# FFN-norm column mean on split f32r operands, and last-layer query projections narrowed to the tail tokens

A Trainium2 kernel in raw Bass, reviewed for correctness before it was run.

## The reference

~~~python
import jax, jax.numpy as jnp
from jax import lax
import numpy as np
D_MODEL = 1024
BATCH = 1
SEQ = 512
DEPTH = 2
CHUNK = 64
N_META = 16
WINDOW = 128
WINDOW_CHUNKS = WINDOW // CHUNK
HEAD_DIM = 64
ATTN_WIDTH = D_MODEL // 2
N_Q_HEADS = ATTN_WIDTH // HEAD_DIM
N_KV_HEADS = max(1, N_Q_HEADS // 4)
GQA_GROUP = N_Q_HEADS // N_KV_HEADS
KV_WIDTH = N_KV_HEADS * HEAD_DIM
ROPE_THETA = 10000.0
POOL_WIDTH = D_MODEL - ATTN_WIDTH
POOL_SIZES = (2, 4, 8, 16)
N_POOL_GROUPS = len(POOL_SIZES)
POOL_GROUP = POOL_WIDTH // N_POOL_GROUPS
IN_WIDTH = ATTN_WIDTH + 2 * KV_WIDTH + POOL_WIDTH
MIX_WIDTH = ATTN_WIDTH + POOL_WIDTH
D_FF = ((8 * D_MODEL // 3 + 127) // 128) * 128
CONV_WIDTH = 3
EPS = 1e-6
NEG_INF = -1e30
kernel_name = "hymba_swa_sink_pool_convffn"
def rms_norm(x, g):
    xf = x.astype(jnp.float32)
    y = xf * lax.rsqrt(jnp.mean(xf * xf, axis=-1, keepdims=True) + EPS)
    return (y * g.astype(jnp.float32)).astype(x.dtype)
def rope_tables(length):
    inv = 1.0 / (ROPE_THETA ** (jnp.arange(0, HEAD_DIM, 2, dtype=jnp.float32) / HEAD_DIM))
    ang = jnp.arange(length, dtype=jnp.float32)[:, None] * inv[None, :]
    return jnp.cos(ang), jnp.sin(ang)
def apply_rope(x, cos, sin):
    xf = x.astype(jnp.float32)
    x1, x2 = jnp.split(xf, 2, axis=-1)
    c = cos[None, :, None, :]
    s = sin[None, :, None, :]
    return jnp.concatenate([x1 * c - x2 * s, x2 * c + x1 * s], axis=-1).astype(x.dtype)
def sink_softmax(s, sink):
    sk = sink.astype(jnp.float32)[..., None]
    m = jnp.maximum(jnp.max(s, axis=-1, keepdims=True), sk)
    p = jnp.exp(s - m)
    return p / (jnp.sum(p, axis=-1, keepdims=True) + jnp.exp(sk - m))
def window_stack(t, n_chunks):
    tp = jnp.pad(t, ((0, 0), (WINDOW_CHUNKS - 1, 0), (0, 0), (0, 0), (0, 0)))
    return jnp.concatenate([tp[:, i:i + n_chunks] for i in range(WINDOW_CHUNKS)], axis=2)
def sliding_sink_attention(q, k, v, sinks):
    B, L = q.shape[:2]
    nc = (L - N_META) // CHUNK
    sk = sinks.reshape(N_KV_HEADS, GQA_GROUP)
    km, vm = k[:, :N_META], v[:, :N_META]
    qm = q[:, :N_META].reshape(B, N_META, N_KV_HEADS, GQA_GROUP, HEAD_DIM)
    s_m = jnp.einsum('bqkgd,bmkd->bqkgm', qm, km, preferred_element_type=jnp.float32)
    p_m = sink_softmax(s_m, sk).astype(v.dtype)
    o_m = jnp.einsum('bqkgm,bmkd->bqkgd', p_m, vm).reshape(B, N_META, N_Q_HEADS * HEAD_DIM)
    qr = q[:, N_META:].reshape(B, nc, CHUNK, N_KV_HEADS, GQA_GROUP, HEAD_DIM)
    kr = k[:, N_META:].reshape(B, nc, CHUNK, N_KV_HEADS, HEAD_DIM)
    vr = v[:, N_META:].reshape(B, nc, CHUNK, N_KV_HEADS, HEAD_DIM)
    kw = window_stack(kr, nc)
    vw = window_stack(vr, nc)
    s_meta = jnp.einsum('bcqkgd,bmkd->bcqkgm', qr, km, preferred_element_type=jnp.float32)
    s_win = jnp.einsum('bcqkgd,bcnkd->bcqkgn', qr, kw, preferred_element_type=jnp.float32)
    chunk_idx = jnp.arange(nc)[:, None]
    back = jnp.repeat(jnp.arange(WINDOW_CHUNKS - 1, -1, -1), CHUNK)[None, :]
    valid = (chunk_idx - back) >= 0
    s_win = jnp.where(valid[None, :, None, None, None, :], s_win, NEG_INF)
    p = sink_softmax(jnp.concatenate([s_meta, s_win], axis=-1), sk).astype(v.dtype)
    o_r = (jnp.einsum('bcqkgm,bmkd->bcqkgd', p[..., :N_META], vm)
           + jnp.einsum('bcqkgn,bcnkd->bcqkgd', p[..., N_META:], vw))
    o_r = o_r.reshape(B, nc * CHUNK, N_Q_HEADS * HEAD_DIM)
    return jnp.concatenate([o_m, o_r], axis=1)
def multiscale_pool(u, w_pool, scale):
    B, L = u.shape[:2]
    uf = u.astype(jnp.float32).reshape(B, L, N_POOL_GROUPS, POOL_GROUP)
    cs = jnp.cumsum(uf, axis=1)
    t = jnp.arange(L)
    outs = []
    for gi, w in enumerate(POOL_SIZES):
        c = cs[:, :, gi]
        prev = jnp.pad(c, ((0, 0), (w, 0), (0, 0)))[:, :L]
        cnt = jnp.minimum(t + 1, w).astype(jnp.float32)[None, :, None]
        outs.append((c - prev) / cnt - uf[:, :, gi])
    pooled = jnp.stack(outs, axis=2).astype(u.dtype)
    y = jnp.einsum('blgc,gcd->blgd', pooled, w_pool).reshape(B, L, POOL_WIDTH)
    return y * scale
def causal_dwconv(h, w, b):
    L = h.shape[1]
    hp = jnp.pad(h, ((0, 0), (CONV_WIDTH - 1, 0), (0, 0)))
    y = b
    for i in range(CONV_WIDTH):
        y = y + hp[:, i:i + L] * w[i]
    return y
def setup_inputs(seed: int = 0) -> dict:
    key = jax.random.key(seed)
    ks = jax.random.split(key, 17)
    def nrm(k, shape, scale):
        return scale * jax.random.normal(k, shape, jnp.float32)
    return {
        "x": nrm(ks[0], (BATCH, SEQ, D_MODEL), 1.0),
        "meta_tokens": nrm(ks[1], (N_META, D_MODEL), 1.0),
        "attn_norm_g": 1.0 + nrm(ks[2], (DEPTH, D_MODEL), 0.02),
        "w_in": nrm(ks[3], (DEPTH, D_MODEL, IN_WIDTH), D_MODEL ** -0.5),
        "q_norm_g": 1.0 + nrm(ks[4], (DEPTH, HEAD_DIM), 0.02),
        "k_norm_g": 1.0 + nrm(ks[5], (DEPTH, HEAD_DIM), 0.02),
        "sinks": nrm(ks[6], (DEPTH, N_Q_HEADS), 0.5),
        "w_pool": nrm(ks[7], (DEPTH, N_POOL_GROUPS, POOL_GROUP, POOL_GROUP), POOL_GROUP ** -0.5),
        "pool_scale": 1.0 + nrm(ks[8], (DEPTH, POOL_WIDTH), 0.02),
        "w_out": nrm(ks[9], (DEPTH, MIX_WIDTH, D_MODEL), MIX_WIDTH ** -0.5),
        "ffn_norm_g": 1.0 + nrm(ks[10], (DEPTH, D_MODEL), 0.02),
        "w_gate": nrm(ks[11], (DEPTH, D_MODEL, D_FF), D_MODEL ** -0.5),
        "w_up": nrm(ks[12], (DEPTH, D_MODEL, D_FF), D_MODEL ** -0.5),
        "conv_w": nrm(ks[13], (DEPTH, CONV_WIDTH, D_FF), CONV_WIDTH ** -0.5),
        "conv_b": nrm(ks[14], (DEPTH, D_FF), 0.01),
        "w_down": nrm(ks[15], (DEPTH, D_FF, D_MODEL), D_FF ** -0.5),
    }
def reference(x, meta_tokens, attn_norm_g, w_in, q_norm_g, k_norm_g, sinks, w_pool,
              pool_scale, w_out, ffn_norm_g, w_gate, w_up, conv_w, conv_b, w_down):
    B = x.shape[0]
    meta = jnp.broadcast_to(meta_tokens.astype(x.dtype)[None], (B, N_META, x.shape[-1]))
    h = jnp.concatenate([meta, x], axis=1)
    L = h.shape[1]
    cos, sin = rope_tables(L)
    q_scale = HEAD_DIM ** -0.5
    splits = [ATTN_WIDTH, ATTN_WIDTH + KV_WIDTH, ATTN_WIDTH + 2 * KV_WIDTH]
    for l in range(DEPTH):
        xn = rms_norm(h, attn_norm_g[l])
        proj = xn @ w_in[l]
        q, k, v, u = jnp.split(proj, splits, axis=-1)
        q = q.reshape(B, L, N_Q_HEADS, HEAD_DIM)
        k = k.reshape(B, L, N_KV_HEADS, HEAD_DIM)
        v = v.reshape(B, L, N_KV_HEADS, HEAD_DIM)
        q = apply_rope(rms_norm(q, q_norm_g[l]), cos, sin) * q_scale
        k = apply_rope(rms_norm(k, k_norm_g[l]), cos, sin)
        attn = sliding_sink_attention(q, k, v, sinks[l])
        pool = multiscale_pool(u, w_pool[l], pool_scale[l])
        h = h + jnp.concatenate([attn, pool], axis=-1) @ w_out[l]
        xn = rms_norm(h, ffn_norm_g[l])
        g = causal_dwconv(xn @ w_gate[l], conv_w[l], conv_b[l])
        h = h + (jax.nn.gelu(g, approximate=False) * (xn @ w_up[l])) @ w_down[l]
    return h[:, N_META:]
_drawn_inputs = setup_inputs
def setup_inputs(seed=0):
    import zlib
    import numpy as np
    out = dict(_drawn_inputs(seed))
    spreads = {}
    factors = {'attn_norm_g': 3.397,
     'q_norm_g': 8.0,
     'k_norm_g': 8.0,
     'sinks': 8.0,
     'pool_scale': 3.806,
     'ffn_norm_g': 2.938,
     'conv_b': 8.0}
    for name, (base, spread) in spreads.items():
        noise = np.random.default_rng([zlib.crc32(name.encode()), seed]).standard_normal(out[name].shape)
        drawn = base * np.exp(spread * noise) if base else spread * noise
        out[name] = __import__('jax').numpy.asarray(drawn.astype(out[name].dtype))
    for name, factor in factors.items():
        out[name] = (out[name] * factor).astype(out[name].dtype)
    return out
~~~

## The kernel before

This version passed the check below.

Parts that the change does not touch are left out, as marked.

~~~python
import concourse.bass as bass
from concourse import mybir
from contextlib import ExitStack
D_MODEL, SEQ, DEPTH = 1024, 512, 2
CHUNK, N_META, HEAD_DIM = 64, 16, 64
N_Q_HEADS, N_KV_HEADS = 8, 2
ATTN_WIDTH = N_Q_HEADS * HEAD_DIM
KV_WIDTH = N_KV_HEADS * HEAD_DIM
POOL_WIDTH = D_MODEL - ATTN_WIDTH
POOL_SIZES = (2, 4, 8, 16)
IN_WIDTH = ATTN_WIDTH + 2 * KV_WIDTH + POOL_WIDTH
D_FF = ((8 * D_MODEL // 3 + 127) // 128) * 128
EPS = 1e-6
ROPE_THETA = 10000.0
P = 128
L = N_META + SEQ
HALF = L // 2
TAIL0 = N_META - 4
TAIL_HALF = (L - TAIL0) // 2
KT = D_MODEL // P
FT = D_FF // P
FI = FT // 2
UC = 2 * P
PAD = max(POOL_SIZES)
NCH = SEQ // CHUNK
NB = NCH + 1
NKEY = N_META + 2 * CHUNK
NWIN = NCH - 1
META_ROWS = P // 4
U_KV, U_Q, U_U23, U_U01, U_POOL, U_OUT = 0, 1, 3, 4, 5, 6
U_FFN = U_OUT + D_MODEL // UC
CHUNKS = [(0, 4), (4, 8), (8, FI)]
PLAN = [("plain", u) for u in range(U_FFN)]
# ... lines 34 to 36 left out
UNITS = len(PLAN)
UNIT_OF = {item: u for u, item in enumerate(PLAN)}
DOWNS = 8
REST0, REST1 = CHUNKS[2]
PRODUCTS = {"P1": (0, 0, (0, 0), ((0, 0),)), "P2": (0, 1, (0, 1), ((0, 0),)), "P3": (2, 2, (1, 0), ((0, 1),)),
            "P4": (3, 6, (1, 1), ((1, 0),)), "P5": (1, 3, (1, 0), ((1, 1),)), "P6": (1, 4, (0, 0), ((0, 1),)),
            "P7": (2, 5, (0, 0), ((1, 0), (1, 1)))}
W_OF = {"P1": ("ext", 0), "P2": ("ext", 1), "P4": ("ext", 2), "P5": ("base", 0), "P6": ("base", 1), "P3": ("base", 2),
        "P7": ("base", 3)}
ORDER = ("P1", "P5", "P2", "P6", "P3", "P4", "P7")
FIRST_ORDER = ("P1", "P2", "P5", "P4", "P6", "P3", "P7")
R_AG, R_FG, R_PS, R_CW = 0, KT, 2 * KT, 2 * KT + 4
R_CB = R_CW + 3 * FT
R_QG, R_KG = R_CB + FT, R_CB + FT + 1
NPAR = R_KG + 1
C_ID, C_BLK, C_ONE, C_CNT, C_COS, C_SIN = 0, P, 2 * P, 3 * P, 3 * P + 4 * PAD, 3 * P + 4 * PAD + L
NCONST = C_SIN + L
FILL = [("u2a", KT), ("u2b", KT), ("u1a", KT), ("m3a", 1), ("m3b", 1), ("u1b", KT), ("u0a", KT), ("u0b", KT), ("m2a",
        1), ("m2b", 1), ("m1a", 1), ("m1b", 1), ("m0a", 1), ("m0b", 1)]
FILL_ROWS = [(name, k) for name, rows in FILL for k in range(rows)]
OUT_PARTS = [(0, (7, 6), (0, 1)), (0, (0, 1, 2, 3), (0,)), (1, (7, 6), (0, 1)), (1, (0, 1, 2, 3), (0,)), (0, (5,), (0, 1)),
             (1, (5,), (0, 1)), (0, (4,), (0, 1)), (1, (4,), (0, 1)), (0, (0, 1, 2, 3), (1,)), (1, (0, 1, 2, 3), (1,))]
class Psum:
    PROLOGUE = [2, 2, 1, 1, 1, 1]
# ... lines 61 to 81 left out
def build_trunk(nc, x, meta_tokens, attn_norm_g, w_in, q_norm_g, k_norm_g, sinks, w_pool, pool_scale,
                w_out, ffn_norm_g, w_gate, w_up, conv_w, conv_b, w_down, const, out):
    f32, f32r = mybir.dt.float32, mybir.dt.float32r
    ALU, ACT, AX = mybir.AluOpType, mybir.ActivationFunctionType, mybir.AxisListType
    ps = Psum()
    with ExitStack() as ctx:
        def sb(stack, name, shape, dt=f32):
            return stack.enter_context(nc.sbuf_tensor(name, shape, dt))
        def sem(name):
            return ctx.enter_context(nc.semaphore(name))
# ... lines 92 to 99 left out
        block_mean = cst[:, C_BLK:C_BLK + P]
        all_mean = cst[:, C_ONE:C_ONE + P]
        pool_fix = cst[:, C_CNT:C_CNT + 4 * PAD].rearrange("p (g t) -> p g t", g=4)
        cos, sin = cst[:, C_COS:C_COS + L], cst[:, C_SIN:C_SIN + L]
        rinv = sb(ctx, "rinv", [P, L])
        sumsq = sb(ctx, "sumsq", [P, L])
        sq = sb(ctx, "sq", [P, 2, L])
        q_sin, q_cos = sq[:, 0], sq[:, 1]
        ms_work = sb(ctx, "ms_work", [P, L])
        par_all = sb(ctx, "par_all", [P, DEPTH, NPAR])
        sink_all = sb(ctx, "sink_all", [P, DEPTH, 4])
        eps = sb(ctx, "eps", [P, 1])
        log_eps = sb(ctx, "log_eps", [P, 1])
        with ExitStack() as sc:
            q_rot = sb(sc, "q_rot", [P, N_KV_HEADS, NB, 2 * CHUNK])
            k_dup = sb(sc, "k_dup", [P, N_KV_HEADS, L])
            v_T = sb(sc, "v_T", [P, L])
            v_win = sb(sc, "v_win", [P, NWIN, P])
            v_meta = sb(sc, "v_meta", [P, N_KV_HEADS, P])
            u_sb = sb(sc, "u_sb", [P, 2, PAD + L])
            run_a = sb(sc, "run_a", [P, PAD + L])
            run_b = sb(sc, "run_b", [P, PAD + L])
            pooled = sb(sc, "pooled", [P, 2, L])
            pool_hi = sb(sc, "pool_hi", [P, 2, L], f32r)
            pool_lo = sb(sc, "pool_lo", [P, 2, L], f32r)
# ... lines 125 to 138 left out
            nm = sb(sc, "nm", [P, 2, 4])
            sink_arg = sb(sc, "sink_arg", [P, 2, 4])
            sink_exp = sb(sc, "sink_exp", [P, 2, 4])
            row_sum = sb(sc, "row_sum", [P, 2, 4])
            den = sb(sc, "den", [P, 2, 4])
            rden = sb(sc, "rden", [P, 2, 4])
        with ExitStack() as sc:
            m_op = [sb(sc, f"m_op_{n}", [P, 7, 4, HALF], f32r) for n in ("hi", "lo")]
            with ExitStack() as sd:
                w_ext = [[sb(sd, f"w_ext_{n}{s}", [P, 3, 4, P], f32r) for n in ("hi", "lo")] for s in range(2)]
                w_sum = sb(sd, "w_sum", [P, 4, 4, P])
                work = sb(sd, "work", [P, 4, L])
                up, conv = [work[:, c] for c in range(2)], [work[:, 2 + c] for c in range(2)]
                gate = [sb(sd, f"gate{c}", [P, 2 + L]) for c in range(2)]
            y_out = sb(sc, "y_out", [P, SEQ // P, D_MODEL])
        w_base = [[w[s][:].rearrange("p k c -> p (k c)").rearrange("p (o k c) -> p o k c", o=4, k=4)
                   for w in (w_hi, w_lo)] for s in range(2)]
        m_rest = [m[:].rearrange("p o k t -> p (o k t)")[:, 0:KT * L].rearrange("p (k t) -> p k t", k=KT) for m in m_op]
        m_sum = work[:, 2:4].rearrange("p a t -> p (a t)").rearrange("p (o t) -> p o t", o=4)
        with ExitStack() as sc:
            x_in = sb(sc, "x_in", [P, SEQ // P, D_MODEL])
            meta_in = sb(sc, "meta_in", [N_META, D_MODEL])
            par_in = sb(sc, "par_in", [NPAR, DEPTH, P])
            sink_in = sb(sc, "sink_in", [P, DEPTH, 2, 2])
        slot = [ctx.enter_context(nc.psum_tensor(f"slot{s}", [P, 2, 512], f32)) for s in range(4)]
        area = {4: slot[3][:, 1, 0:HALF], 5: slot[2][:, 1, 0:HALF]}
        meta_T = slot[3][:, 0, 4 * CHUNK:4 * CHUNK + P]
        def halves(s):
            return slot[s][:, :, 0:HALF]
        def tok(ap):
            return ap.rearrange("p (a t) -> p a t", a=2)
        def tail_halves(s):
            return slot[s][:, :, 0:TAIL_HALF]
        x_loaded = [sem(f"x_loaded{t}") for t in range(SEQ // P)]
# ... lines 173 to 185 left out
        evac = [sem(f"evac{s}") for s in range(6)]
        eps_ready, ones_ready = sem("eps_ready"), sem("ones_ready")
        h_copied = sem("h_copied")
        gain_loaded = sem("gain_loaded")
        xhi_first, xlo_first = sem("xhi_first"), sem("xlo_first")
        q0hi_split, q0lo_split = sem("q0hi_split"), sem("q0lo_split")
        prep_ready = sem("prep_ready")
        qk_loaded = sem("qk_loaded")
        kraw_loaded, khi_split, klo_split = sem("kraw_loaded"), sem("khi_split"), sem("klo_split")
        xhi_ready, xlo_ready = sem("xhi_ready"), sem("xlo_ready")
        sq_ready = sem("sq_ready")
        sq_added = sem("sq_added")
        run_ready = sem("run_ready")
        pooled_ready = sem("pooled_ready")
        phi_ready, plo_ready = sem("phi_ready"), sem("plo_ready")
        headsq_ready = sem("headsq_ready")
        headn_ready = sem("headn_ready")
        qtab_ready = sem("qtab_ready")
        sine_ready = sem("sine_ready")
        rots_ready = sem("rots_ready")
        q_ready = sem("q_ready")
        rotc_ready = sem("rotc_ready")
        k_ready = sem("k_ready")
        kwin_ready = sem("kwin_ready")
        sink_ready = sem("sink_ready")
# ... lines 211 to 227 left out
        X_SLOT, X_FILL = (2, 3, 0, 1), (1, 1, 2, 1)
        ROTATED = ["q0", "k", "q1", "q2", "q3"]
        GROUPS = (3, 2, 1, 0)
        HALF_TILES = [(g, half) for g in GROUPS[1:] for half in range(2)]
# ... lines 232 to 338 left out
        def operand_lo(dve, l, unit, n):
            d = down_turn(l, unit)
            dve.wait_ge(opnd_hi[n], d + 1)
            (dst, src), (hi, _) = operand(unit, n, 1), operand(unit, n, 0)
            nc.vector.tensor_tensor(dst, src, hi.bitcast(f32), ALU.subtract).then_inc(opnd_lo[n], 1)
        def norm_added(l, norm, k):
            return sq_added, (l * 2 + norm) * (KT - 1) + k
        def blocks(weights):
            return weights.rearrange("(k p) c -> p k c", p=P)
        BLOCKS = [(0, N_META), (N_META, N_META + CHUNK)] + [(N_META + c * CHUNK, NKEY) for c in range(1, NCH)]
# ... lines 349 to 413 left out
        def _(pe):
            def open_slot(name, l, turn=0):
                s = ps.slot(name)
                pe.wait_ge(evac[s], ps.before(name, l, turn))
                return s
            def dense(s, ws, col, rows, a_hi, a_lo, first=True, last=True, ready=None, part=None, real=False, tail=False):
                if real:
                    dst = [(slice(N_META, L), slot[s][:, 0, 0:SEQ])]
# ... lines 422 to 439 left out
            def turned(t, tiles, dst):
                for n, k in enumerate(tiles):
                    ins = nc.tensor.transpose(dst[:, n * P:(n + 1) * P], h[:, k, N_META + t * P:N_META + (t + 1) * P], ident)
                return ins
            def column_mean(name, l, weights, src, semaphore, count):
                s = open_slot(name, l)
                pe.wait_ge(semaphore, count)
# ... lines 447 to 467 left out
            def token_tile(t):
# ... lines 469 to 475 left out
                ins.then_inc(filled[s], 1)
            def first_rows(s, col, half, k0, k1, passes, ready=None):
                for k in range(k0, k1):
                    for n in passes:
                        w, a = ((w_hi, x_hi), (w_hi, x_lo), (w_lo, x_hi))[n]
                        if ready is not None and n == 1:
                            pe.wait_ge(ready, k + 1)
                        ins = nc.tensor.matmul(slot[s][:, half, 0:HALF], w[0][:, k, col:col + P],
                                               a[:, k, half * HALF:(half + 1) * HALF],
# ... lines 485 to 519 left out
            ins.then_inc(filled[s_k], 1)
            first_rows(s_v, P, 1, 0, KT, (0, 1, 2)).then_inc(filled[s_v], 1)
            pe.wait_ge(const_loaded, 16)
            eight = [(k, k) for k in range(KT)]
            for l in range(DEPTH):
                def project(name, unit, ready=None):
                    c = int(name in ("v", "u3", "q1", "q3"))
                    s = open_slot(name, l)
                    if l == 0 and name == "q0":
                        pe.wait_ge(q0lo_split, 1)
                    elif c == 0 or name == "u3" or (l == 0 and name == "q1"):
                        pe.wait_ge(lo_split[unit % 2], slot_turn(l, unit) + 2)
                    if name == "q0":
                        dense(s, unit % 2, c * P, eight[0:3], x_hi, x_lo, last=False)
                        column_mean("attn_norm", l, all_mean, sumsq, sq_added, l * (2 * (KT - 1)) + (KT - 1))
                        dense(s, unit % 2, c * P, eight[3:], x_hi, x_lo, first=False).then_inc(filled[s], 1)
                        return
                    dense(s, unit % 2, c * P, eight, x_hi, x_lo, ready=ready).then_inc(filled[s], 1)
                def q_means(kv, b0, b1):
                    s = ps.slot(f"qn{kv}")
                    if b0 == 0:
                        open_slot(f"qn{kv}", l)
                        pe.wait_ge(headsq_ready, l * 5 + (2 * kv + 3))
                    for b in range(b0, b1):
                        ins = nc.tensor.matmul(slot[s][:, 0, 2 * b:2 * b + 2], head_sq[:, b, :],
                                               cst[:, C_BLK:C_BLK + P:HEAD_DIM], start=True, stop=True)
                    if b1 == NB:
                        ins.then_inc(filled[s], 1)
                if l > 0:
                    s = open_slot("k", l)
                    pe.wait_ge(lo_split[U_KV % 2], slot_turn(l, U_KV) + 2)
                    dense(s, U_KV % 2, 0, eight[0:6], x_hi, x_lo, last=False,
                          ready=lambda k: pe.wait_ge(xlo_ready, l * (2 * KT) + (k + 1)))
                    sv = open_slot("v", l)
                    for part in (0, 1):
                        if part == 1:
                            dense(sv, U_KV % 2, P, eight[0:2], x_hi, x_lo, last=False)
                        for k in (6, 7):
                            pe.wait_ge((xhi_ready, xlo_ready)[part], l * (2 * KT) + (k + 1))
                            for w, a in (((w_hi, x_hi), (w_lo, x_hi)), ((w_hi, x_lo),))[part]:
                                for half in range(2):
                                    ins = nc.tensor.matmul(slot[s][:, half, 0:HALF], w[U_KV % 2][:, k, 0:P],
                                                           a[:, k, half * HALF:(half + 1) * HALF],
                                                           start=False, stop=part == 1 and k == KT - 1)
                    ins.then_inc(filled[s], 1)
                    dense(sv, U_KV % 2, P, eight[2:], x_hi, x_lo, first=False).then_inc(filled[sv], 1)
                project("q0", U_Q)
                s, ahead = open_slot("q1", l), 3 if l == 0 else 1
                if l == 0:
                    pe.wait_ge(lo_split[U_Q % 2], slot_turn(l, U_Q) + 2)
                dense(s, U_Q % 2, P, eight[0:ahead], x_hi, x_lo, last=False)
                s = open_slot("v_T", l)
                pe.wait_ge(evac[ps.slot("v")], ps.before("v", l) + 1)
                flat = slot[s][:].rearrange("p a t -> p (a t)")
                for w in range(NWIN):
                    t0 = N_META + w * CHUNK
                    nc.tensor.transpose(flat[:, w * P:(w + 1) * P], v_T[:, t0:t0 + P], ident)
                nc.tensor.transpose(flat[0:N_META, NWIN * P:(NWIN + 1) * P], v_T[:, 0:N_META], ident)\
                  .then_inc(filled[s], 1)
                k_squares = head_sq[:].rearrange("p b q -> p (b q)")[:, 0:L]
                column_mean("k_sq", l, block_mean, k_squares, headsq_ready, l * 5 + 1)
                dense(ps.slot("q1"), U_Q % 2, P, eight[ahead:], x_hi, x_lo, first=False).then_inc(filled[ps.slot("q1")], 1)
                project("q2", U_Q + 1)
                project("q3", U_Q + 1)
                def u3_rows(a, b):
                    s = ps.slot("u3")
                    if a == 0:
                        open_slot("u3", l)
                        pe.wait_ge(lo_split[U_U23 % 2], slot_turn(l, U_U23) + 2)
                    ins = dense(s, U_U23 % 2, P, eight[a:b], x_hi, x_lo, first=a == 0, last=b == KT)
                    if b == KT:
                        ins.then_inc(filled[s], 1)
                def fill(a, b):
                    for n in range(a, b):
# ... lines 594 to 766 left out
                for t in range(2, KT):
# ... lines 768 to 771 left out
                    if t % 2 == 0:
                        pe.wait_ge(lo_split[unit % 2], slot_turn(l, unit) + 2)
                    dense(s, unit % 2, (t % 2) * P, rows, mix_hi, mix_lo, tail=l + 1 == DEPTH).then_inc(filled[s], 1)
                def mlp_tiles(i):
                    for n, name in enumerate(("gate0", "gate1", "up0", "up1")):
                        unit = UNIT_OF[name[:-1], i]
                        if not is_plain(unit - 2):
                            pe.wait_ge(h_added, 8 * (down_turn(l, unit - 2) + 1))
                        s = open_slot(name, l, i)
                        if n % 2 == 0:
                            pe.wait_ge(lo_split[unit % 2], slot_turn(l, unit) + 2)
                        first = n == 0 and i == 0
                        dense(s, unit % 2, (n % 2) * P, eight, x_hi, x_lo,
                              ready=(lambda k: pe.wait_ge(xlo_ready, l * (2 * KT) + (KT + k + 1))) if first else None,
                              real=n >= 2 and l + 1 == DEPTH,
                              tail=n < 2 and l + 1 == DEPTH).then_inc(filled[s], 1)
                        if first:
                            column_mean("ffn_norm", l, all_mean, sumsq, sq_added,
                                        l * (2 * (KT - 1)) + 2 * (KT - 1))
                width = half_tokens(l)[0]
                def product(name, unit, kks, first, last, passes=((0, 0), (0, 1), (1, 0))):
                    d, s = down_turn(l, unit), unit % 2
                    op, m, (pair, half), _ = PRODUCTS[name]
                    (kind, wn), part = W_OF[name], w_ext if W_OF[name][0] == "ext" else w_base
                    pe.wait_ge(opnd_lo[op], d + 1)
                    if first and name in ("P6", "P3", "P7"):
                        pe.wait_ge(h_added, added_count(d, {"P6": "P1", "P3": "P5", "P7": "P6"}[name]))
                    dst = slot[(2 if s == 0 else 0) + pair][:, half, 0:width]
                    for kk in kks:
                        for n, (w, a) in enumerate(passes):
                            ins = nc.tensor.matmul(dst, part[s][w][:, wn, kk], m_op[a][:, m, kk, 0:width],
                                                   start=first and kk == kks[0] and n == 0 and name in ("P1", "P2", "P4", "P5"),
                                                   stop=last and kk == kks[-1] and n + 1 == len(passes), skip_group_check=True)
# ... lines 805 to 855 left out
            def last_tile(e, rows, dst, tokens):
# ... lines 857 to 860 left out
                return ins
            pe.wait_ge(lo_split[unit % 2], slot_turn(last, unit) + 2)
            s = open_slot("down6", last)
            last_tile(0, range(n), slot[s][:, 0, 0:SEQ], slice(N_META, L)).then_inc(filled[s], 1)
            for k in (4, 5):
                pe.wait_ge(evac[ps.slot(f"down{k}")], ps.before(f"down{k}", last) + 1)
            for t in range(SEQ // P):
                pe.wait_ge(y_first, t + 1)
                turned(t, (4, 5), slot[t][:, 1, 0:2 * P])
            s = open_slot("down7", last)
            last_tile(1, range(n), slot[s][:, 0, 0:SEQ // 2], slice(N_META, N_META + SEQ // 2)).then_inc(filled[s], 1)
            pe.wait_ge(evac[ps.slot("down6")], ps.before("down6", last) + 1)
            for t in range(SEQ // P):
                turned(t, (6,), slot[t][:, 1, 2 * P:3 * P]).then_inc(yt_most, 1)
            end = slot[ps.slot("down4")][:, 0, 0:SEQ // 2]
            last_tile(1, range(n - 2), end, slice(N_META + SEQ // 2, L))
            pe.wait_ge(evac[ps.slot("down7")], ps.before("down7", last) + 1)
            for t in range(2):
                ins = turned(t, (7,), slot[ps.slot("down5")][:, 0, t * P:(t + 1) * P])
# ... lines 880 to 886 left out
        def _(pool):
# ... lines 888 to 897 left out
            for l in range(DEPTH):
# ... lines 899 to 908 left out
                def rotated(n):
# ... lines 910 to 912 left out
                    if name == "k":
                        pool.wait_ge(headn_ready, l + 1)
                        nc.gpsimd.tensor_tensor(rot_c[:], k_dup[:, 0], cos, ALU.mult).then_inc(rotc_ready, 1)
                        return
                    j = int(name[1])
# ... lines 918 to 925 left out
                def group(n):
# ... lines 927 to 937 left out
                    nc.gpsimd.tensor_tensor(run_a[:, PAD:2 * PAD], run_a[:, PAD:2 * PAD], pool_fix[:, g],
                                            ALU.mult).then_inc(run_ready, 1)
                for n in range(5):
                    rotated(n)
# ... lines 942 to 955 left out
        def _(act):
# ... lines 957 to 966 left out
            def square(l, norm, k):
                if k >= 2:
                    act.wait_ge(*norm_added(l, norm, max(1, k - 2)))
                nc.scalar.activation(sq[:, k % 2], h[:, k], ACT.Square).then_inc(sq_ready, 1)
            def next_norm(l, j):
# ... lines 972 to 1013 left out
            for l in range(DEPTH):
# ... lines 1015 to 1056 left out
                def out_split_hi(a, b, semaphore):
                    s = U_OUT % 2
                    act.wait_ge(*last_user_done(l, U_OUT))
                    act.wait_ge(raw_loaded[s], load_turn(l, U_OUT) * 32 + 32)
                    nc.scalar.activation(w_hi[s][:, a:b], raw[s][:, a:b], ACT.Copy).then_inc(semaphore, 1)
                root("attn_norm", rinv[:])
                split_hi(act, l, 2)
                act.wait_ge(evac[ps.slot("k")], ps.before("k", l) + 1)
                nc.scalar.activation(head_sq[:].rearrange("p b q -> p (b q)")[:, 0:L], k_dup[:, 0], ACT.Square)\
                  .then_inc(headsq_ready, 1)
                if l == 0:
                    act.wait_ge(prep_ready, 1)
                    act.wait_ge(const_loaded, 16)
                nc.scalar.activation(q_sin, sin, ACT.Copy, scale=par[:, R_QG:R_QG + 1])
                nc.scalar.activation(q_cos, cos, ACT.Copy, scale=par[:, R_QG:R_QG + 1]).then_inc(qtab_ready, 1)
                s = ps.slot("v_T")
                act.wait_ge(filled[s], ps.before("v_T", l) + 1)
                flat = slot[s][:].rearrange("p a t -> p (a t)")
                act.wait_ge(vmeta_zero, l + 1)
                for t in range(4):
                    j2, kv = divmod(t, 2)
                    nc.scalar.activation(v_meta[t * META_ROWS:t * META_ROWS + N_META, kv,
                                                j2 * HEAD_DIM:(j2 + 1) * HEAD_DIM],
                                         flat[0:N_META, NWIN * P + kv * HEAD_DIM:NWIN * P + (kv + 1) * HEAD_DIM],
                                         ACT.Copy)
                nc.scalar.activation(v_win[:, 0:4].rearrange("p w d -> p (w d)"), flat[:, 0:4 * P], ACT.Copy)
# ... lines 1083 to 1085 left out
                act.wait_ge(filled[s], ps.before("k_sq", l) + 1)
                nc.scalar.activation(tok(ms_work[:]), halves(s), ACT.Sqrt, bias=eps[:]).then_inc(evac[s], 1)
                q_squares(0)
                shift(0)
# ... lines 1090 to 1176 left out
                pool_map_hi(3, 1)
                heads_hi(7)
                probs_out(8)
                heads_hi(8)
                split_hi(act, l, U_OUT + 1)
                for j in range(4):
                    if j < 3:
                        split_hi(act, l, U_OUT + 2 + j)
                    for k in (2 * j, 2 * j + 1):
                        act.wait_ge(evac[ps.slot(f"out{k}")], ps.before(f"out{k}", l) + 1)
                        gain_hi(l, R_FG, k)
                        square(l, 1, k)
                split_hi(act, l, U_OUT + 5)
                root("ffn_norm", rinv[:])
                roots.close()
                t0 = N_META if l + 1 == DEPTH else 0
                width, (na, nb) = half_tokens(l)
                def tap2(i, c):
                    g = ps.slot(f"gate{c}")
                    act.wait_ge(evac[g], ps.before(f"gate{c}", l, i) + 1)
                    if i > 0:
                        act.wait_ge(mlo_ready, parts_before(l, i))
                        act.wait_ge(*gated_done(l, i - 1, c))
                    tap = R_CW + 2 * FT + 2 * i + c
                    nc.scalar.activation(conv[c][:, t0:], gate[c][:, 2 + t0:], ACT.Copy, scale=par[:, tap:tap + 1])\
# ... lines 1202 to 1274 left out
        def _(dve):
# ... lines 1276 to 1286 left out
            def add_square(l, norm, k):
# ... lines 1288 to 1292 left out
                else:
                    dve.wait_ge(*norm_added(l, norm, k - 1))
                    ins = nc.vector.tensor_tensor(sumsq[:], sumsq[:], sq[:, k % 2], ALU.add)
                ins.then_inc(sq_added, 1)
            def copy_tile(t):
                s = X_SLOT[t]
# ... lines 1299 to 1317 left out
            nc.vector.tensor_tensor(w_lo[0][:, :, 0:P], raw[0][:, :, 0:P], w_hi[0][:, :, 0:P].bitcast(f32),
                                    ALU.subtract).then_inc(klo_split, 1)
            for k in range(2, 4):
                gain_half(0, k, xhi_first, xlo_first)
# ... lines 1322 to 1326 left out
            nc.vector.tensor_tensor(w_lo[0][:, :, P:UC], raw[0][:, :, P:UC], w_hi[0][:, :, P:UC].bitcast(f32),
                                    ALU.subtract).then_inc(lo_split[0], 1)
            for k in range(KT):
                gain_half(1, k, xhi_ready, xlo_ready)
            dve.wait_ge(q0hi_split, 1)
            nc.vector.tensor_tensor(w_lo[1][:, :, 0:P], raw[1][:, :, 0:P], w_hi[1][:, :, 0:P].bitcast(f32),
                                    ALU.subtract).then_inc(q0lo_split, 1)
            dve.wait_ge(filled[1], 2)
            nc.vector.tensor_copy(par_all[:, :, KT:], slot[1][:, 1, 0:DEPTH * NPAR]
# ... lines 1336 to 1339 left out
            nc.vector.tensor_tensor(w_lo[1][:, :, P:UC], raw[1][:, :, P:UC], w_hi[1][:, :, P:UC].bitcast(f32),
                                    ALU.subtract).then_inc(lo_split[1], 1)
            nc.vector.tensor_scalar(par_all[:, :, R_QG:R_QG + 1], par_all[:, :, R_QG:R_QG + 1],
                                    float(HEAD_DIM) ** -0.5, None, ALU.mult).then_inc(prep_ready, 1)
            dve.wait_ge(const_loaded, 16)
            for l in range(DEPTH):
                par, nsink = par_all[:, l], sink_all[:, l]
                def inverse_rms_ready(name):
                    dve.wait_ge(evac[ps.slot(name)], ps.before(name, l) + 1)
                def scaled(name, dst, turn=0):
                    s = ps.slot(name)
                    dve.wait_ge(filled[s], ps.before(name, l, turn) + 1)
                    nc.vector.tensor_tensor(tok(dst), halves(s), tok(rinv[:]), ALU.mult).then_inc(evac[s], 1)
                def q_tile(j):
                    if j >= 2:
                        dve.wait_ge(q_ready, l * 4 + (j - 1))
                    scaled(f"q{j}", head[:, j % 2])
                rot = Chain(dve, dve_rot, l, 2)
                def sine_part(n):
                    name = ROTATED[n]
                    if n > 0:
                        dve.wait_ge(rots_ready, l * 5 + n)
                    if name == "k":
                        dve.wait_ge(headn_ready, l + 1)
                        nc.vector.tensor_tensor(sine, k_dup[:, 0], sin, ALU.mult).then_inc(sine_ready, 1)
                        return
                    dve.wait_ge(evac[ps.slot(name)], ps.before(name, l) + 1)
                    nc.vector.tensor_tensor(sine, head[:, int(name[1]) % 2], q_sin, ALU.mult).then_inc(sine_ready, 1)
                def pooled_tile(n):
                    dve.wait_ge(run_ready, l * 4 + (n + 1))
# ... lines 1370 to 1374 left out
                def pooled_lo(n):
                    dve.wait_ge(phi_ready, l * 4 + (n + 1))
                    nc.vector.tensor_tensor(pool_lo[:, n % 2], pooled[:, n % 2], pool_hi[:, n % 2].bitcast(f32),
                                            ALU.subtract).then_inc(plo_ready, 1)
                inverse_rms_ready("attn_norm")
                scaled("k", k_dup[:, 0])
# ... lines 1381 to 1388 left out
                nc.vector.scalar_tensor_tensor(k_dup[:, 0], k_dup[:, 0], par[:, R_KG:R_KG + 1], ms_work[:],
                                               ALU.mult, ALU.mult).then_inc(headn_ready, 1)
                sine_part(1)
                q_tile(1)
# ... lines 1393 to 1416 left out
                def u_half(i):
# ... lines 1418 to 1423 left out
                    nc.vector.tensor_tensor(u_sb[:, n % 2, PAD + h0:PAD + h0 + HALF], area[s], rinv[:, h0:h0 + HALF],
                                            ALU.mult).then_inc(evac[s], 1)
                def pool_map_lo(n, half):
                    g = GROUPS[n]
# ... lines 1428 to 1439 left out
                def row_maxima(b):
# ... lines 1441 to 1447 left out
                    ch.link(nc.vector.tensor_tensor(nm[:, y], nmax[:, y], nsink, ALU.min))
                    nc.vector.tensor_tensor(sink_arg[:, y], nm[:, y], nsink, ALU.subtract).then_inc(sink_ready, 1)
                def divide(b):
                    nk, s, y = BLOCKS[b][1], ps.slot(f"scores{b}"), b % 2
# ... lines 1452 to 1542 left out
                def add_to_h(name, k):
                    s = ps.slot(name)
                    dve.wait_ge(filled[s], ps.before(name, l) + 1)
                    if l + 1 == DEPTH:
                        nc.vector.tensor_tensor(tok(h[:, k, TAIL0:]), tail_halves(s), tok(h[:, k, TAIL0:]), ALU.add)\
                          .then_inc(evac[s], 1)
                        return
                    nc.vector.tensor_tensor(tok(h[:, k]), halves(s), tok(h[:, k]), ALU.add).then_inc(evac[s], 1)
                def add_rest(k):
                    s = ps.slot(f"down{k}")
# ... lines 1553 to 1555 left out
                    dve.wait_ge(filled[s], ps.before(f"down{k}", l) + 1)
                    n = SEQ if k < KT - 1 else SEQ // 2
                    rows = h[:, k, N_META:N_META + n]
                    nc.vector.tensor_tensor(rows, slot[s][:, 0, 0:n], rows, ALU.add).then_inc(evac[s], 1)
                for j in range(4):
                    for k in (2 * j, 2 * j + 1):
                        add_to_h(f"out{k}", k)
                    if j < 3:
                        split_lo(dve, l, U_OUT + 2 + j)
                    for k in (2 * j, 2 * j + 1):
                        gain_lo(l, R_FG, k)
                        add_square(l, 1, k)
                split_lo(dve, l, U_OUT + 5)
                inverse_rms_ready("ffn_norm")
                for c in range(2):
                    nc.vector.memset(gate[c][:, 0:2], 0.0)
                t0 = N_META if l + 1 == DEPTH else 0
                width, (na, nb) = half_tokens(l)
                conv_link = Chain(dve, dve_conv, l, FT)
                def gate_tile(i, c):
                    if l + 1 == DEPTH:
                        s = ps.slot(f"gate{c}")
                        dve.wait_ge(filled[s], ps.before(f"gate{c}", l, i) + 1)
                        nc.vector.tensor_tensor(tok(gate[c][:, 2 + TAIL0:]), tail_halves(s), tok(rinv[:, TAIL0:]),
                                                ALU.mult).then_inc(evac[s], 1)
                    else:
                        scaled(f"gate{c}", gate[c][:, 2:], i)
                def earlier_taps(i, c):
# ... lines 1584 to 1587 left out
                    nc.vector.scalar_tensor_tensor(conv[c][:, t0:], gate[c][:, t0:L], w0,
                                                   conv[c][:, t0:], ALU.mult, ALU.add).then_inc(conv_ready, 1)
                def up_tile(i, c):
                    if i > 0:
                        dve.wait_ge(mlo_ready, parts_before(l, i))
                    if l + 1 == DEPTH:
                        s = ps.slot(f"up{c}")
                        dve.wait_ge(filled[s], ps.before(f"up{c}", l, i) + 1)
                        nc.vector.tensor_tensor(up[c][:, N_META:], slot[s][:, 0, 0:SEQ], rinv[:, N_META:],
                                                ALU.mult).then_inc(evac[s], 1)
                    else:
                        scaled(f"up{c}", up[c][:], i)
# ... lines 1600 to 1605 left out
                def middle_sums(i):
# ... lines 1607 to 1609 left out
                    tmp = m_sum[:, :, 0:width]
                    nc.vector.tensor_tensor(tmp[:, 0], up[0][:, nb], up[0][:, na], ALU.subtract).then_inc(msum_ready, 1)
                    dve.wait_ge(msum_ready, n + 1)
                    nc.vector.tensor_tensor(tmp[:, 1], up[1][:, nb], tmp[:, 0], ALU.subtract).then_inc(msum_ready, 1)
                    dve.wait_ge(msum_ready, n + 2)
                    nc.vector.tensor_tensor(tmp[:, 2], up[0][:, na], tmp[:, 1], ALU.subtract).then_inc(msum_ready, 1)
                    nc.vector.tensor_tensor(tmp[:, 3], up[1][:, na], tmp[:, 1], ALU.subtract).then_inc(msum_ready, 1)
                def middle_lo(i):
                    kk, done = i - CHUNKS[chunk_of(i)][0], parts_before(l, i)
# ... lines 1619 to 1627 left out
                    for n, (a, b) in enumerate(((0, 1), (1, 3), (3, 7))):
                        dve.wait_ge(mhi_ready, done + n + 1)
                        nc.vector.tensor_tensor(m_op[1][:, a:b, kk, 0:width], sources[n],
                                                m_op[0][:, a:b, kk, 0:width].bitcast(f32), ALU.subtract)\
                          .then_inc(mlo_ready, 1)
                def operand_sums(unit, part):
                    d, s = down_turn(l, unit), unit % 2
                    r = unit_rows(unit) // 2
# ... lines 1636 to 1638 left out
                    if part == 0:
# ... lines 1640 to 1643 left out
                        dve.wait_ge(sum_ready, 4 * d + 1)
                        nc.vector.tensor_tensor(sums[:, 1], sums[:, 0], a11, ALU.subtract).then_inc(sum_ready, 1)
                        return
                    if d > 0:
                        dve.wait_ge(opnd_lo[2], d)
                    dve.wait_ge(sum_ready, 4 * d + 2)
                    nc.vector.tensor_tensor(sums[:, 2], a12, sums[:, 1], ALU.subtract).then_inc(sum_ready, 1)
                    nc.vector.tensor_tensor(sums[:, 3], a21, a11, ALU.subtract).then_inc(sum_ready, 1)
                def add_product(unit, name):
                    d, s, j = down_turn(l, unit), unit % 2, PLAN[unit][1] % 4
# ... lines 1654 to 1762 left out
_INS = ["x", "meta_tokens", "attn_norm_g", "w_in", "q_norm_g", "k_norm_g", "sinks", "w_pool", "pool_scale",
        "w_out", "ffn_norm_g", "w_gate", "w_up", "conv_w", "conv_b", "w_down"]
def kernel(**inputs):
# ... lines 1766 to 1770 left out
    for name in _INS:
        a = _np.ascontiguousarray(inputs[name])
        arrays[f"in_{name}"] = a
        args.append(nc.dram_tensor(f"in_{name}", a.shape, mybir.dt.from_np(a.dtype), kind="ExternalInput").ap())
    table = constant_table()
    arrays["const_table"] = table
    args.append(nc.dram_tensor("const_table", table.shape, mybir.dt.float32, kind="ExternalInput").ap())
    args.append(nc.dram_tensor("out", (1, SEQ, D_MODEL), mybir.dt.float32, kind="ExternalOutput").ap())
# ... lines 1779 to 1782 left out
~~~

## The change

The FFN norm's cross-partition mean moves from a plain fp32 matmul to f32r. `sumsq` is split into a rounded high part and a remainder, and both are accumulated against an f32r copy of the mean matrix. In the last layer only tokens from `TAIL0` onward reach the output, so the four query projections and their scaling by `rinv` cover 516 tokens instead of 528. Keys, values and the pooling branch keep every token.

~~~diff
--- before.py
+++ after.py
@@ -108,8 +108,9 @@
         ms_work = sb(ctx, "ms_work", [P, L])
         par_all = sb(ctx, "par_all", [P, DEPTH, NPAR])
         sink_all = sb(ctx, "sink_all", [P, DEPTH, 4])
         eps = sb(ctx, "eps", [P, 1])
+        mean_r = sb(ctx, "mean_r", [P, P], f32r)
         log_eps = sb(ctx, "log_eps", [P, 1])
         with ExitStack() as sc:
             q_rot = sb(sc, "q_rot", [P, N_KV_HEADS, NB, 2 * CHUNK])
             k_dup = sb(sc, "k_dup", [P, N_KV_HEADS, L])
@@ -147,8 +148,9 @@
             with ExitStack() as sd:
                 w_ext = [[sb(sd, f"w_ext_{n}{s}", [P, 3, 4, P], f32r) for n in ("hi", "lo")] for s in range(2)]
                 w_sum = sb(sd, "w_sum", [P, 4, 4, P])
                 work = sb(sd, "work", [P, 4, L])
+                sum_parts = [sb(sd, f"sum_{n}", [P, L], f32r)[:] for n in ("hi", "lo")]
                 up, conv = [work[:, c] for c in range(2)], [work[:, 2 + c] for c in range(2)]
                 gate = [sb(sd, f"gate{c}", [P, 2 + L]) for c in range(2)]
             y_out = sb(sc, "y_out", [P, SEQ // P, D_MODEL])
         w_base = [[w[s][:].rearrange("p k c -> p (k c)").rearrange("p (o k c) -> p o k c", o=4, k=4)
@@ -194,8 +196,9 @@
         kraw_loaded, khi_split, klo_split = sem("kraw_loaded"), sem("khi_split"), sem("klo_split")
         xhi_ready, xlo_ready = sem("xhi_ready"), sem("xlo_ready")
         sq_ready = sem("sq_ready")
         sq_added = sem("sq_added")
+        sumhi_ready, sumlo_ready, mean_ready = sem("sumhi_ready"), sem("sumlo_ready"), sem("mean_ready")
         run_ready = sem("run_ready")
         pooled_ready = sem("pooled_ready")
         phi_ready, plo_ready = sem("phi_ready"), sem("plo_ready")
         headsq_ready = sem("headsq_ready")
@@ -528,14 +531,15 @@
                     if l == 0 and name == "q0":
                         pe.wait_ge(q0lo_split, 1)
                     elif c == 0 or name == "u3" or (l == 0 and name == "q1"):
                         pe.wait_ge(lo_split[unit % 2], slot_turn(l, unit) + 2)
+                    tail = l + 1 == DEPTH and name[0] == "q"
                     if name == "q0":
-                        dense(s, unit % 2, c * P, eight[0:3], x_hi, x_lo, last=False)
+                        dense(s, unit % 2, c * P, eight[0:3], x_hi, x_lo, last=False, tail=tail)
                         column_mean("attn_norm", l, all_mean, sumsq, sq_added, l * (2 * (KT - 1)) + (KT - 1))
-                        dense(s, unit % 2, c * P, eight[3:], x_hi, x_lo, first=False).then_inc(filled[s], 1)
+                        dense(s, unit % 2, c * P, eight[3:], x_hi, x_lo, first=False, tail=tail).then_inc(filled[s], 1)
                         return
-                    dense(s, unit % 2, c * P, eight, x_hi, x_lo, ready=ready).then_inc(filled[s], 1)
+                    dense(s, unit % 2, c * P, eight, x_hi, x_lo, ready=ready, tail=tail).then_inc(filled[s], 1)
                 def q_means(kv, b0, b1):
                     s = ps.slot(f"qn{kv}")
                     if b0 == 0:
                         open_slot(f"qn{kv}", l)
@@ -566,9 +570,9 @@
                 project("q0", U_Q)
                 s, ahead = open_slot("q1", l), 3 if l == 0 else 1
                 if l == 0:
                     pe.wait_ge(lo_split[U_Q % 2], slot_turn(l, U_Q) + 2)
-                dense(s, U_Q % 2, P, eight[0:ahead], x_hi, x_lo, last=False)
+                dense(s, U_Q % 2, P, eight[0:ahead], x_hi, x_lo, last=False, tail=l + 1 == DEPTH)
                 s = open_slot("v_T", l)
                 pe.wait_ge(evac[ps.slot("v")], ps.before("v", l) + 1)
                 flat = slot[s][:].rearrange("p a t -> p (a t)")
                 for w in range(NWIN):
@@ -577,9 +581,9 @@
                 nc.tensor.transpose(flat[0:N_META, NWIN * P:(NWIN + 1) * P], v_T[:, 0:N_META], ident)\
                   .then_inc(filled[s], 1)
                 k_squares = head_sq[:].rearrange("p b q -> p (b q)")[:, 0:L]
                 column_mean("k_sq", l, block_mean, k_squares, headsq_ready, l * 5 + 1)
-                dense(ps.slot("q1"), U_Q % 2, P, eight[ahead:], x_hi, x_lo, first=False).then_inc(filled[ps.slot("q1")], 1)
+                dense(ps.slot("q1"), U_Q % 2, P, eight[ahead:], x_hi, x_lo, first=False, tail=l + 1 == DEPTH).then_inc(filled[ps.slot("q1")], 1)
                 project("q2", U_Q + 1)
                 project("q3", U_Q + 1)
                 def u3_rows(a, b):
                     s = ps.slot("u3")
@@ -785,10 +789,17 @@
                               ready=(lambda k: pe.wait_ge(xlo_ready, l * (2 * KT) + (KT + k + 1))) if first else None,
                               real=n >= 2 and l + 1 == DEPTH,
                               tail=n < 2 and l + 1 == DEPTH).then_inc(filled[s], 1)
                         if first:
-                            column_mean("ffn_norm", l, all_mean, sumsq, sq_added,
-                                        l * (2 * (KT - 1)) + 2 * (KT - 1))
+                            sn = open_slot("ffn_norm", l)
+                            pe.wait_ge(mean_ready, 1)
+                            pe.wait_ge(sumlo_ready, l + 1)
+                            for part in range(2):
+                                for half in range(2):
+                                    ins = nc.tensor.matmul(slot[sn][:, half, 0:HALF], mean_r[:],
+                                                           sum_parts[part][:, half * HALF:(half + 1) * HALF],
+                                                           start=part == 0, stop=part == 1)
+                            ins.then_inc(filled[sn], 1)
                 width = half_tokens(l)[0]
                 def product(name, unit, kks, first, last, passes=((0, 0), (0, 1), (1, 0))):
                     d, s = down_turn(l, unit), unit % 2
                     op, m, (pair, half), _ = PRODUCTS[name]
@@ -1066,8 +1077,9 @@
                   .then_inc(headsq_ready, 1)
                 if l == 0:
                     act.wait_ge(prep_ready, 1)
                     act.wait_ge(const_loaded, 16)
+                    nc.scalar.activation(mean_r[:], all_mean, ACT.Copy).then_inc(mean_ready, 1)
                 nc.scalar.activation(q_sin, sin, ACT.Copy, scale=par[:, R_QG:R_QG + 1])
                 nc.scalar.activation(q_cos, cos, ACT.Copy, scale=par[:, R_QG:R_QG + 1]).then_inc(qtab_ready, 1)
                 s = ps.slot("v_T")
                 act.wait_ge(filled[s], ps.before("v_T", l) + 1)
@@ -1185,8 +1197,10 @@
                     for k in (2 * j, 2 * j + 1):
                         act.wait_ge(evac[ps.slot(f"out{k}")], ps.before(f"out{k}", l) + 1)
                         gain_hi(l, R_FG, k)
                         square(l, 1, k)
+                act.wait_ge(*norm_added(l, 1, KT - 1))
+                nc.scalar.activation(sum_parts[0], sumsq[:], ACT.Copy).then_inc(sumhi_ready, 1)
                 split_hi(act, l, U_OUT + 5)
                 root("ffn_norm", rinv[:])
                 roots.close()
                 t0 = N_META if l + 1 == DEPTH else 0
@@ -1352,9 +1366,15 @@
                     nc.vector.tensor_tensor(tok(dst), halves(s), tok(rinv[:]), ALU.mult).then_inc(evac[s], 1)
                 def q_tile(j):
                     if j >= 2:
                         dve.wait_ge(q_ready, l * 4 + (j - 1))
-                    scaled(f"q{j}", head[:, j % 2])
+                    if l + 1 == DEPTH:
+                        s = ps.slot(f"q{j}")
+                        dve.wait_ge(filled[s], ps.before(f"q{j}", l) + 1)
+                        nc.vector.tensor_tensor(tok(head[:, j % 2, TAIL0:]), tail_halves(s), tok(rinv[:, TAIL0:]),
+                                                ALU.mult).then_inc(evac[s], 1)
+                    else:
+                        scaled(f"q{j}", head[:, j % 2])
                 rot = Chain(dve, dve_rot, l, 2)
                 def sine_part(n):
                     name = ROTATED[n]
                     if n > 0:
@@ -1564,8 +1584,12 @@
                         split_lo(dve, l, U_OUT + 2 + j)
                     for k in (2 * j, 2 * j + 1):
                         gain_lo(l, R_FG, k)
                         add_square(l, 1, k)
+                dve.wait_ge(sumhi_ready, l + 1)
+                dve.wait_ge(*norm_added(l, 1, KT - 1))
+                nc.vector.tensor_tensor(sum_parts[1], sumsq[:], sum_parts[0].bitcast(f32), ALU.subtract)\
+                  .then_inc(sumlo_ready, 1)
                 split_lo(dve, l, U_OUT + 5)
                 inverse_rms_ready("ffn_norm")
                 for c in range(2):
                     nc.vector.memset(gate[c][:, 0:2], 0.0)
~~~

## The check

The check is the build for the chip, then a run in the instruction-level simulator with its race detector on. The run must end, and the outputs must be finite and agree with the reference within bounds. The ways it can end:

A. it passes
B. a data race: two accesses to the same memory (SBUF, PSUM or DRAM) that nothing orders, a PSUM bank conflict among them
C. a semaphore race: a wait that different increments can meet, or an increment or clear that is not ordered with a wait and can change what the wait sees
D. deadlock or hang: instructions wait on each other for ever, whether the build finds the cycle, the simulator stops, or the run times out
E. NaN or inf turns up in an output or on the way
F. wrong values: finite, but they differ from the reference by more than the check allows
G. a read of memory that was never written or still holds another tile's data, or an access out of bounds
H. the build refuses the kernel: no space, an operand or instruction that the hardware rules do not allow, or a check of the builder such as low-precision accumulation
I. the chip stops the program with an error

## The review, before the run

**Semaphore counts.** `norm_added(l, 1, KT - 1)` is (2l+1)·7+7 = 14l+14, the same count the old `column_mean` waited for. `sumhi_ready` and `sumlo_ready` each rise once per layer and are awaited at `l + 1`. `mean_ready` rises once, under `if l == 0`, and is awaited at 1. Each has one incrementing engine. `filled` and `evac` counts do not change.

**Deadlock.** ACT waits for the eighth square's add. DVE issues that add before waiting on `sumhi_ready`, and ACT's eighth `square` precedes its own new wait. PE reaches the mean after gate0. Gate0 needs `x_lo` and the split of unit 10, both issued before DVE's new wait. There is no cycle.

**`sumsq`.** It is read by ACT (high) and DVE (low). It's next writer is DVE's next-norm `add_square`, and DVE has already waited on `sumhi_ready`, so the overwrite is ordered after ACT's read. DVE's own read after write is covered by its explicit `norm_added` wait.

**`sum_parts` to PE.** `sumlo_ready` implies `sumhi_ready` through DVE. The matmuls interleave the two halves, but each half has its own 2 KiB bank, with start on part 0 and stop on part 1. `sn` goes through `open_slot` as before.

**SBUF aliasing.** `sum_parts` sits after `work`, at about 100352 to 104576 within the scope, and pushes `gate` up by 4224 bytes. Attention scratch may share those bytes. ACT writes only after the eighth sum, which follows the evacuation of out7 and hence all attention work feeding it. Layer 1 attention starts long after PE's layer 0 read. `y_out` covers only the `w_ext` range. `mean_r` is in `ctx` and is not aliased.

**Space.** Visible and inferred persistent tensors come to about 117 KB. The second scope grows from 104592 to 108816 bytes, and `mean_r` adds 512. The total is about 226.7 KB against 229376 physical bytes. The old total of about 222 KB already exceeded the usual 208 KiB left after DMA scratch, so the scratch must be reduced in the hidden setup lines. Roughly 2.7 KB remains, which a 4 KiB scratch would exceed. This cannot be closed from the visible code.

**Query tail shapes.** Both pieces of q0 and both of q1 pass `tail`, and q2 and q3 get it through `project`. The destination is the same two 258-column halves that the last-layer gate and out tiles use. `q_tile` reads `tail_halves(s)` and writes `head[:, j % 2, TAIL0:]`, 516 = 2·258. No k, v or u projection is narrowed.

**Least trusted: `head[:, :, 0:12]` in layer 1.** `sine_part` still reads the full `head[:, int(name[1]) % 2]`, and the other consumers of `head` are not narrowed either. Those columns were fully written in layer 0, so they are not never-written NaN. They now hold layer 0 queries or finite FFN operands from aliased buffers.

The reads are ordered. The old code wrote the same bytes at this point after the same FFN users, and readers follow DVE's `evac`.

The garbage affects only query tokens 0 to 11. Each is normalised by its own mean square, its softmax is per row, and finite values cannot leak through an identity transpose. The out product reads `mix` with `tail`, and `add_to_h` touches only `TAIL0:`. The convolution starts at token 16 and reaches back to 14, which is above 12.

The remaining risk is an ownership check that objects to stale bytes. These are raw `sbuf_tensor` allocations whose scopes all close before any instruction is emitted, so a release-based check has nothing to act on.

**Numerics.** The mean weight should be 1/1024, a power of two and exact in f32r. High plus rounded remainder keeps nearly full fp32 precision. Both operands are produced as f32r by ACT or DVE, the same pattern as `w_hi` and `w_lo`.

Chances: A 67%, B 6%, C 1%, D 3%, E 3%, F 4%, G 8%, H 7%, I 1%.

Forecast: A.

## The result

The version read memory that it had not written, or went out of bounds.

~~~text
RuntimeError: Attempt to read data for sbuf tensor head (id: 38) accessed memory that's potentially conflicting with
  - w_ext_hi1 (line 89, 
~~~

## The repair

A later version passed the same check. Against the failing version:

~~~diff
--- before.py
+++ after.py
@@ -1364,18 +1364,20 @@
                     s = ps.slot(name)
                     dve.wait_ge(filled[s], ps.before(name, l, turn) + 1)
                     nc.vector.tensor_tensor(tok(dst), halves(s), tok(rinv[:]), ALU.mult).then_inc(evac[s], 1)
                 def q_tile(j):
                     if j >= 2:
                         dve.wait_ge(q_ready, l * 4 + (j - 1))
                     if l + 1 == DEPTH:
                         s = ps.slot(f"q{j}")
                         dve.wait_ge(filled[s], ps.before(f"q{j}", l) + 1)
+                        if j < 2:
+                            nc.vector.memset(head[:, j, 0:TAIL0], 0.0)
                         nc.vector.tensor_tensor(tok(head[:, j % 2, TAIL0:]), tail_halves(s), tok(rinv[:, TAIL0:]),
                                                 ALU.mult).then_inc(evac[s], 1)
                     else:
                         scaled(f"q{j}", head[:, j % 2])
                 rot = Chain(dve, dve_rot, l, 2)
                 def sine_part(n):
                     name = ROTATED[n]
                     if n > 0:
                         dve.wait_ge(rots_ready, l * 5 + n)
~~~

## Why

**The lines.** In the last layer the changed `q_tile` no longer fills its buffer. `nc.vector.tensor_tensor(tok(head[:, j % 2, TAIL0:]), tail_halves(s), tok(rinv[:, TAIL0:]),` writes columns 12 to 527, because `TAIL0 = N_META - 4` is 12 and `L` is 528. That is 516 of 528 columns. The readers were not narrowed: `sine_part` still runs `nc.vector.tensor_tensor(sine, head[:, int(name[1]) % 2], q_sin, ALU.mult)` over all 528.

**How the message comes about.**
1. In layer 0, `scaled(f"q{j}", head[:, j % 2])` writes both halves of `head` in full, and layer 0 attention reads them.
2. The layer 0 FFN then uses `w_ext`, allocated under a later `with ExitStack() as sc:`. The earlier scope has closed by then, so its bytes are given out again. The tool names `w_ext_hi1` as sharing bytes with `head`.
3. In layer 1, `q_tile` reclaims columns 12 to 527 for `head`. Any of columns 0 to 11 that lie under `w_ext_hi1` were last written through that tensor.
4. A full-width read of `head` touches those columns. The simulator refuses bytes that still belong to another tensor.

Before the change, step 3 wrote all 528 columns, so the same overlap did no harm. In layer 0 the `else` branch still writes everything, so only the last layer can fail this way.

**The repair.** The cure is `if j < 2:` with `nc.vector.memset(head[:, j, 0:TAIL0], 0.0)`. It gives the missing 12 columns a write through `head` before any layer 1 reader. One memset for each half is enough. `q_tile(2)` and `q_tile(3)` reuse the same halves, and for them `q_tile` writes only from `TAIL0` on, so, as far as the printed lines show, the zeros remain. No new semaphore appears. The memset precedes, on the Vector engine, the `tensor_tensor` that carries `.then_inc(evac[s], 1)`, and the repaired version passed with the race detector on.

The memset makes the bytes defined; it does not stop work on tokens 0 to 11. A zero column gives a zero mean square. The printed root for the keys adds `eps`; the one for the queries is left out, but the repaired version passed a check that refuses NaN and inf. As far as the printed lines show, those tokens do not reach the output. `add_to_h` touches only `h[:, k, TAIL0:]` in the last layer. To that extent the repair replaces stale data on which the output does not depend. Narrowing every reader of `head` to `TAIL0:` was not run; it could leave the same gap in a buffer those readers fill, whose own readers would then need the same treatment.

**What has nothing to do with it.** The f32r column mean is unchanged between the failing and the passing version: `mean_r`, `sum_parts`, the three new semaphores and the two-part matmul. `sum_parts` is allocated after `w_ext`, so it does not move `w_ext_hi1`. The `tail=` arguments on the query matmuls also stay as they were.

**Not settled.** The message is cut off after one conflicting tensor and does not name the reading instruction. `sine_part` is a reader in the printed code; the ACT squares and the GpSimd rotation are left out. The exact offset of `head`, and which of its halves was read, are not shown either.

## On a chip

Probably only the checker objects. Nothing shown says that the chip tracks which tensor owns a byte; it would read finite leftover operands as queries for tokens 0 to 11, and the printed `add_to_h` drops those rows in the last layer. This rests on the visible code alone: part of the attention path is left out, and no run shows the output with the stale columns.

## The review in hindsight

The review named the cause and chose another letter. It found that `sine_part` reads all of `head`, that columns 0 to 11 are not written in layer 1, and that they hold "layer 0 queries or finite FFN operands from aliased buffers". It also called this the least trusted place.

The step that went wrong is: "These are raw `sbuf_tensor` allocations whose scopes all close before any instruction is emitted, so a release-based check has nothing to act on." It assumed that ownership is judged when a scope closes. The tool objected to the read itself, and reported a conflict with another tensor. The review's "not never-written NaN" answered only one part of case G; another part is memory that still holds another tile's data.

The code was enough to suspect it, although the declaration of `head` is left out. The first scope closes before the second allocates `m_op` and `w_ext`, so the two share addresses. Layer 0's FFN writes the second set between the two layers' uses of `head`. The old full-width `scaled` call was what made `head` own all its bytes again in layer 1.

The harmlessness argument for tokens 0 to 11 concerned values, which this check did not reach.

## What to carry to other kernels

When a change narrows a write, list every reader of that buffer and compare widths; each must be narrowed too, and the buffer it fills then checked in the same way, or the remainder must be written before the reads. If the buffer shares its bytes with tensors of another phase, an earlier full write does not count once that phase has run in between. Showing that the stale values cannot reach the output does not pass a simulator that refuses to read bytes belonging to another tensor.
